# A change to a kernel

A Trainium2 kernel in Tile. Each change is traced through the code before it is run; then its result is given, and at the end why.

## The inputs

From the reference program:

~~~python
D_MODEL = 1024
BATCH = 1
SEQ = 1024
DEPTH = 2
N_HEADS = D_MODEL // 128
QK_NOPE_DIM = 64
QK_ROPE_DIM = 32
QK_HEAD_DIM = QK_NOPE_DIM + QK_ROPE_DIM
V_HEAD_DIM = 64
ATTN_WIDTH = N_HEADS * V_HEAD_DIM
Q_LORA_RANK = D_MODEL // 4
KV_LORA_RANK = D_MODEL // 4
ROPE_THETA = 10000.0
Q_BLOCK = 128
FOURIER_WIDTH = D_MODEL // 2
FOURIER_GROUP_DIM = 128
N_FOURIER_GROUPS = FOURIER_WIDTH // FOURIER_GROUP_DIM
N_BRANCHES = 2
NORM_EPS = 1e-6
IN_WIDTH = (Q_LORA_RANK + KV_LORA_RANK + QK_ROPE_DIM + ATTN_WIDTH
            + 2 * FOURIER_WIDTH + N_BRANCHES * D_MODEL)
DEPTH_2 = 1
D_MIX = D_MODEL
ATT_HEADS = 8
ATT_HEAD_DIM = 64
ATT_WIDTH = ATT_HEADS * ATT_HEAD_DIM
KV_LATENT = 128
IDX_HEADS = 8
IDX_DIM = 32
TOPK_MAX = 256
SSM_WIDTH = D_MIX - ATT_WIDTH
GROUP_CH = 16
N_GROUPS = SSM_WIDTH // GROUP_CH
STATE = 64
DT_MIN = 0.001
DT_MAX = 0.1
LN_EPS = 1e-5
RMS_EPS = 1e-6
DEEPNORM_ALPHA = (2 * DEPTH_2) ** 0.25
DEEPNORM_BETA = (8 * DEPTH_2) ** -0.25
def setup_inputs(seed=0):
    out = dict(first_inputs(seed))
    for name, value in second_inputs(seed + 1).items():
        if name != "x":
            out[name + "_2"] = value
    return out
def setup_inputs(seed=0):
    import zlib
    import numpy as np
    out = dict(_drawn_inputs(seed))
    spreads = {}
    factors = {'norm_g': 4.479,
     'q_latent_g': 8.0,
     'kv_latent_g': 8.0,
     'w_uq': 3.597,
     'w_ukv': 3.25,
     'q_head_g': 8.0,
     'k_head_g': 8.0,
     'w_attn_proj': 3.245,
     'b_merge': 8.0,
     'kv_norm_g_2': 8.0,
     'w_uk_2': 3.288,
     'w_uv_2': 2.678,
     'log_dt_2': 64.0,
     'a_re_2': 64.0,
     'a_im_2': 64.0,
     'b_re_2': 64.0,
     'b_im_2': 64.0,
     'c_re_2': 64.0,
     'c_im_2': 64.0,
     'b_glu_2': 64.0,
     'ln_b_2': 5.699}
    for name, (base, spread) in spreads.items():
        noise = np.random.default_rng([zlib.crc32(name.encode()), seed]).standard_normal(out[name].shape)
        drawn = base * np.exp(spread * noise) if base else spread * noise
        out[name] = __import__('jax').numpy.asarray(drawn.astype(out[name].dtype))
    for name, factor in factors.items():
        out[name] = (out[name] * factor).astype(out[name].dtype)
    return out
~~~

## The kernel

This version passes the check below. Parts that the changes do not touch are left out, as marked.

~~~python
import math
from contextlib import ExitStack
import numpy as np
import concourse.bass as bass
import concourse.tile as tile
from concourse import mybir
from concourse._compat import with_exitstack
from concourse.masks import make_identity
F32 = mybir.dt.float32
F32R = mybir.dt.float32r
I32 = mybir.dt.int32
BF16 = mybir.dt.bfloat16
U16 = mybir.dt.uint16
AF = mybir.ActivationFunctionType
OP = mybir.AluOpType
AX = mybir.AxisListType
S = 1024
D = 1024
NT = 8
H = 8
DK = 96
LAYERS = 2
NSLOT = 44
NMID = 9
TICK = 3.0
S5WAIT = 8
EARLY = 3
DIRECT = 2
PREF = 48
ORDER = (2, 3, 6, 7, 0, 1, 4, 5)
def _round12(a):
    b = np.ascontiguousarray(a, np.float32).view(np.uint32).astype(np.uint64)
    b = ((b + 0x7FF + ((b >> 12) & 1)) >> 12) << 12
    return b.astype(np.uint32).view(np.float32)
C_HI, C_LO, C_CF, C_SF, C_COS, C_SIN, C_ALT, C_END = 0, 2048, 4096, 4224, 4352, 4608, 4864, 5120
def shape_tables():
    t = np.arange(256)
    r = np.arange(256)
    kinds = []
    for fn, odd in ((np.cos, 0), (np.cos, 1), (np.sin, 0), (np.sin, 1)):
        ph = (t[:, None] * (2 * r[None, :] + odd)) % 1024
        kinds.append(fn(2 * np.pi * ph / 1024).astype(np.float32))
    dft = np.stack(kinds).reshape(4, 2, 128, 256).transpose(2, 0, 1, 3).reshape(128, 2048)
    hi = _round12(dft)
    lo = dft - hi
    c = np.arange(128)
    ph = 2 * np.pi * ((c[:, None] * c[None, :]) % 128) / 128
    sc = 1.0 / math.sqrt(S * 128)
    cf = (np.cos(ph) * sc).astype(np.float32)
    sf = (np.sin(ph) * sc).astype(np.float32)
    inv = np.float32(10000.0) ** (-np.arange(16, dtype=np.float32) / np.float32(16))
    ang = np.arange(S, dtype=np.float32)[:, None] * inv[None, :]
    cos = np.cos(ang.astype(np.float64)).astype(np.float32)
    sin = np.sin(ang.astype(np.float64)).astype(np.float32)
    cos2 = np.concatenate([cos, cos], 1).reshape(8, 128, 32).transpose(1, 0, 2).reshape(128, 256)
    sin2 = np.concatenate([-sin, sin], 1).reshape(8, 128, 32).transpose(1, 0, 2).reshape(128, 256)
    alt = np.broadcast_to(np.where(np.arange(256) % 2 == 0, 1.0, -1.0).astype(np.float32), (128, 256))
    return np.ascontiguousarray(np.concatenate([hi, lo, cf, sf, cos2, sin2, alt], 1), np.float32)
class Weights:
    def __init__(self, k):
        self.k = k
        self.chunks = []
        self.loaded = self.cut = self.used = 0
        self.raw = {}
        self.parts = {}
        self.on_act, self.depth = False, 3
    def add(self, *subs):
        self.chunks.append(subs)
    def load(self, upto):
        k = self.k
        while self.loaded < min(upto, len(self.chunks)):
            n = self.loaded
            self.raw[n] = []
            for shape, dmas in self.chunks[n]:
                t = k.s([128] + list(shape), F32, "wraw")
                for dst, src in dmas:
                    k.nc.sync.dma_start(dst(t), src)
                self.raw[n].append(t)
            self.loaded += 1
# ... lines 80 to 95 left out
    def get(self):
        n = self.used
        self.split(n + 1)
        self.load(n + self.depth)
        self.used += 1
        return self.parts.pop(n)
    def ahead(self):
        self.split(self.used + 1)
    def take(self):
        n = self.used
        self.load(n + 1)
        self.used = self.cut = n + 1
        self.load(n + self.depth)
        return self.raw.pop(n)
class Kernel:
    def __init__(self, ctx, tc, a, out):
        self.ctx, self.tc, self.a, self.out = ctx, tc, a, out
        self.nc = tc.nc
        e = ctx.enter_context
        self.cp = e(tc.tile_pool(name="consts", bufs=1))
        self.wp = e(tc.tile_pool(name="work", bufs=1))
        self.pp = e(tc.tile_pool(name="psum", bufs=1, space=bass.MemoryType.PSUM))
        self.dp = e(tc.tile_pool(name="spill", bufs=1, space=bass.MemoryType.DRAM))
        self.n = 0
        self.W = Weights(self)
    def nm(self, name):
        self.n += 1
        return f"{name}_{self.n}"
    def s(self, shape, dt=F32, name="s"):
        return self.wp.tile(shape, dt, tag="s", bufs=NSLOT, name=self.nm(name))
    def m(self, shape, dt=F32, name="m"):
        return self.wp.tile(shape, dt, tag="m", bufs=NMID, name=self.nm(name))
    def sm(self, shape, dt=F32, name="sm"):
        return self.wp.tile(shape, dt, tag="sm", bufs=24, name=self.nm(name))
    def c(self, shape, dt=F32, name="c"):
        return self.cp.tile(shape, dt, name=self.nm(name))
    def A(self, shape, dt=F32):
        return self.pp.tile(shape, dt, tag="A", bufs=2, name=self.nm("pA"))
    def B(self, shape, dt=F32):
        return self.pp.tile(shape, dt, tag="B", bufs=4, name=self.nm("pB"))
    def dram(self, shape, name):
        return self.dp.tile(shape, F32, name=self.nm(name))
# ... lines 138 to 145 left out
        for _ in range(3):
# ... lines 147 to 155 left out
    def split_ps(self, hi, lo, ps):
        self.nc.scalar.activation(hi, ps, AF.Copy)
        self.nc.vector.tensor_tensor(lo, ps, hi.bitcast(F32), op=OP.subtract)
    def mm3(self, ps, terms, first=True, last=True):
        mm = []
        for sh, sl, mh, ml in terms:
            mm += [(sh, mh), (sh, ml), (sl, mh)]
        for i, (st, mv) in enumerate(mm):
            self.nc.tensor.matmul(ps, st, mv, start=first and i == 0, stop=last and i == len(mm) - 1)
    def setup(self):
        nc, a = self.nc, self.a
        self.ident = self.c([128, 128])
        make_identity(nc, self.ident)
        self.identr = self.c([128, 128], F32R)
        nc.vector.tensor_copy(self.identr, self.ident)
        self.hT = None
# ... lines 172 to 183 left out
        at = 0
# ... lines 185 to 217 left out
    def bcast(self, dst, vec, n):
        self.nc.sync.dma_start(dst, bass.AP(tensor=vec.tensor, offset=vec.offset, ap=[[0, 128], [1, n]]))
    def column(self, name, i, n=128):
        j = self.col[name] + i
        return self.cols[:n, j:j + 1]
    def wsub(self, src, k0, nk, c0, nc_):
        ap = src.rearrange("(k p) n -> p k n", p=128)[:, k0:k0 + nk, c0:c0 + nc_]
        return ([nk, nc_], [(lambda t: t, ap)])
    def wsub2(self, src, k0, nk, c0, c1):
        v = src.rearrange("(k p) n -> p k n", p=128)
        return ([nk, 2, 128], [(lambda t, j=j: t[:, :, j, :], v[:, k0:k0 + nk, c:c + 128])
                               for j, c in enumerate((c0, c1))])
# ... lines 230 to 243 left out
        for _ in range(2):
            for c in range(4):
                W.add(self.wsub(a["w_out"][l], 0, 4, 256 * c, 256), self.wsub(a["w_out"][l], 4, 4, 256 * c, 256))
    def act_tiles(self, name):
        return [[[None, None] for _ in range(2)] for _ in range(4)]
    def new_half(self, T, half, name):
        for p in range(4):
            T[p][half] = (self.s([128, 2, 512], F32R, name + "h"), self.s([128, 2, 512], F32R, name + "l"))
    def hT_at(self, T, kt, tok0, n):
        half, o = divmod(tok0, 512)
        hi, lo = T[kt // 2][half]
        return hi[:, kt % 2, o:o + n], lo[:, kt % 2, o:o + n]
    def norm_a(self, l, xs, spread=False):
        nc = self.nc
        ss = self.sm([128, 2])
# ... lines 259 to 282 left out
    def fm(self, T, parts, c0, half):
        ps = self.B([128, 512])
        terms = []
        kt = 0
        for hi, lo in parts:
            for k in range(hi.shape[1]):
                mh, ml = self.hT_at(T, kt, 512 * half, 512)
                terms.append((hi[:, k, c0:c0 + 128], lo[:, k, c0:c0 + 128], mh, ml))
                kt += 1
        self.mm3(ps, terms)
        return ps
    def tm(self, ps, T, parts, tok0, c0=None, n=None):
        terms = []
        kt = 0
        for hi, lo in parts:
            for k in range(hi.shape[1]):
                sh, sl = self.hT_at(T, kt, tok0, 128)
                terms.append((sh, sl, hi[:, k, :], lo[:, k, :]))
                kt += 1
        self.mm3(ps, terms)
    def stage_p1(self, l, T):
# ... lines 304 to 314 left out
        def post(half, cs, ss):
            r = self.rstd(ss, [4, 2], 1.0 / 256, 1e-6)
            cn = []
            for j in range(4):
                c = cs[j]
                for b in range(2):
                    sl = slice(256 * b, 256 * b + 256)
                    nc.vector.scalar_tensor_tensor(c[:, sl], c[:, sl], r[:, j, b:b + 1], latg[:, sl],
                                                   op0=OP.mult, op1=OP.mult)
                cn.append(c)
            return [(2 * half, cn[0:2]), (2 * half + 1, cn[2:4])]
        def trans(pair, cn):
            half, o = pair // 2, 256 * (pair % 2)
            for b, store in ((0, self.cqT), (1, self.ckvT)):
                if pair % 2 == 0:
                    store[half] = self.s([128, 2, 512], F32, "cT")
                ps = self.B([128, 2, 256])
                for k in range(2):
                    for j in range(2):
                        nc.tensor.transpose(ps[:, k, 128 * j:128 * j + 128],
                                            cn[j][:, 256 * b + 128 * k:256 * b + 128 * k + 128], self.ident)
                c = store[half]
                nc.scalar.activation(c[:, :, o:o + 256], ps, AF.Copy)
                if pair % 2 == 1:
                    d = self.dram([128, 1024], "cd")
                    nc.sync.dma_start(d, c.rearrange("p a b -> p (a b)"))
                    store[half] = d
        for half in range(2):
            ss = self.sm([128, 4, 2])
            cs = []
            for j in range(4):
                t = 4 * half + j
                if j % 2 == 0:
                    cpair = self.s([128, 2, 512], F32, "c")
                c = cpair[:, j % 2]
                p1 = self.B([128, 256])
                self.tm(p1, T, wq, 128 * t)
                nc.scalar.activation(c[:, 0:256], p1, AF.Square, accum_out=ss[:, j, 0:1])
                nc.scalar.activation(c[:, 0:256], p1, AF.Copy)
                p2 = self.B([128, 288])
                self.tm(p2, T, wkv, 128 * t)
                nc.scalar.activation(c[:, 256:512], p2[:, 0:256], AF.Square, accum_out=ss[:, j, 1:2])
                nc.scalar.activation(c[:, 256:512], p2[:, 0:256], AF.Copy)
                nc.scalar.activation(self.kpe[:, t, :], p2[:, 256:288], AF.Square, accum_out=ssk[:, t:t + 1])
                nc.scalar.activation(self.kpe[:, t, :], p2[:, 256:288], AF.Copy)
                cs.append(c)
                self.tick()
            if half == 0:
                self.W.ahead()
            for p in pend:
                trans(*p)
            pend = post(half, cs, ss)
            if half == 0:
                for f in self.rest:
                    f()
        self.p1_tail = lambda: [trans(*p) for p in pend]
    def rope_tables(self, l):
        nc, a = self.nc, self.a
        out = {}
        for name, f in (("q_head_g", DK ** -0.5), ("k_head_g", 1.0)):
            g = self.sm([128, 64])
            v = a[name][l]
            for o, lo, n in ((0, 64, 32), (32, 80, 16), (48, 64, 16)):
                self.nc.sync.dma_start(g[:, o:o + n], bass.AP(tensor=v.tensor, offset=v.offset + lo, ap=[[0, 128], [1, n]]))
            t = self.m([128, 2, 8, 32], F32, "rope")
            for j in range(2):
                nc.vector.scalar_tensor_tensor(t[:, j], self.rope[:, j], f,
                                               g[:, None, 32 * j:32 * j + 32].to_broadcast([128, 8, 32]),
                                               op0=OP.mult, op1=OP.mult)
            out[name[0]] = t
        return out
    def stage_fourier(self, l, T):
        nc = self.nc
        tabs = []
        for base in (C_HI, C_LO):
            row = []
            for j in range(2):
                t = self.s([128, 2, 2, 256], F32R, "dft")
                nc.gpsimd.dma_start(t.rearrange("p a b c -> p (a b c)"),
                                    self.a["tables"][:, base + 1024 * j:base + 1024 * j + 1024])
                row.append(t)
            tabs.append(row)
        def tab(part, kind, tt):
            return tabs[part][kind // 2][:, kind % 2, tt, :]
        self.Gd = []
        pend = []
        def dft(g, yh, yl, sp, zs):
            p1 = self.B([128, 512])
            p2 = self.B([128, 512])
            for ps, kinds in ((p1, (0, 1)), (p2, (2, 3))):
                for i, kind in enumerate(kinds):
                    self.mm3(ps[:, 256 * i:256 * i + 256],
                             [(yh[:, tt, kind, :], yl[:, tt, kind, :], tab(0, kind, tt), tab(1, kind, tt))
                              for tt in range(2)])
            p2s = self.m([128, 512], F32, "p2s")
            nc.scalar.activation(p2s[:, 0:256], p2[:, 0:256], AF.Copy)
            nc.vector.scalar_tensor_tensor(p2s[:, 256:512], self.alt, sp[:, 2:3], p2[:, 256:512], op0=OP.mult, op1=OP.add)
            p1e = self.m([128, 256], F32, "p1e")
            nc.vector.scalar_tensor_tensor(p1e, self.alt, sp[:, 0:1], p1[:, 0:256], op0=OP.mult, op1=OP.add)
            f = self.s([128, 1024], F32, "f")
            nc.vector.tensor_tensor(f[:, 0:512:2], p1e, p2s[:, 0:256], op=OP.subtract)
            nc.vector.tensor_tensor(f[:, 1:512:2], p1[:, 256:512], p2s[:, 256:512], op=OP.subtract)
            nc.vector.tensor_tensor(f[:, 1022:512:-2], p1e[:, 1:256], p2s[:, 1:256], op=OP.add)
            nc.vector.tensor_tensor(f[:, 1023:512:-2], p1[:, 256:512], p2s[:, 256:512], op=OP.add)
            nc.vector.tensor_copy(f[:, 512:513], sp[:, 1:2])
            G = self.s([128, 1024], F32, "G")
            nc.vector.tensor_tensor(G, f, zs, op=OP.mult)
            d = self.dram([128, 1024], "Gd")
            nc.sync.dma_start(d, G)
            self.Gd.append(d)
        for g in range(4):
            parts = [(h.rearrange("p k a b -> p k (a b)"), lo.rearrange("p k a b -> p k (a b)")) for h, lo in self.W.get()]
            u = self.s([128, 1024], F32, "u")
            for half in range(2):
                ps = self.fm(T, parts, 0, half)
                nc.scalar.activation(u[:, 512 * half:512 * half + 512], ps, AF.Copy)
                self.tick()
            if g == 0:
                self.p1_tail()
            upm = self.s([128, 2, 512], F32, "upm")
            rev = u[:, 1023:512:-1]
            nc.vector.tensor_tensor(upm[:, 0, 1:512], u[:, 1:512], rev, op=OP.add)
            nc.vector.tensor_tensor(upm[:, 1, 1:512], u[:, 1:512], rev, op=OP.subtract)
            fo = self.s([128, 4, 256], F32, "fold")
            pv, mv = upm[:, 0], upm[:, 1]
            nc.vector.tensor_tensor(fo[:, 0, 0:1], u[:, 0:1], u[:, 512:513], op=OP.add)
            nc.vector.tensor_tensor(fo[:, 1, 0:1], u[:, 0:1], u[:, 512:513], op=OP.subtract)
            nc.vector.memset(fo[:, 2:4, 0:1], 0.0)
            nc.vector.tensor_tensor(fo[:, 0, 1:256], pv[:, 1:256], pv[:, 511:256:-1], op=OP.add)
            nc.vector.tensor_tensor(fo[:, 1, 1:256], pv[:, 1:256], pv[:, 511:256:-1], op=OP.subtract)
            nc.vector.tensor_tensor(fo[:, 2, 1:256], mv[:, 1:256], mv[:, 511:256:-1], op=OP.subtract)
            nc.vector.tensor_tensor(fo[:, 3, 1:256], mv[:, 1:256], mv[:, 511:256:-1], op=OP.add)
            zs = self.s([128, 1024], F32, "zs")
            v = self.sm([128, 3])
            acc = self.sm([128, 1])
            nc.vector.scalar_tensor_tensor(zs[:, 0:256], fo[:, 0, :], 1.0, self.alt, op0=OP.mult, op1=OP.mult, accum_out=acc)
            nc.vector.tensor_copy(v[:, 0:1], pv[:, 256:257])
            nc.vector.tensor_tensor(v[:, 1:2], acc, pv[:, 256:257], op=OP.add)
            nc.vector.tensor_copy(v[:, 2:3], mv[:, 256:257])
            for half in range(2):
                ps = self.fm(T, parts, 128, half)
                z = zs[:, 512 * half:512 * half + 512]
                nc.scalar.activation(z, ps, AF.Sigmoid)
                nc.vector.tensor_tensor(z, ps, z, op=OP.mult)
                if half == 0:
                    if g < 3:
                        self.W.ahead()
                    if pend:
                        dft(*pend.pop())
                self.tick()
            py = self.A([128, 2, 4, 128])
            for tt in range(2):
                for kind in range(4):
                    nc.tensor.matmul(py[:, tt, kind, :], fo[:, kind, 128 * tt:128 * tt + 128],
                                     self.cf[:, 128 * (kind // 2):128 * (kind // 2) + 128], start=True, stop=True)
            px = self.B([128, 4])
            nc.tensor.matmul(px[:, 0:2], self.cf[:, 0:128], v[:, 0:2], start=True, stop=True)
            nc.tensor.matmul(px[:, 2:3], self.cf[:, 128:256], v[:, 2:3], start=True, stop=True)
            sp = self.sm([128, 3])
            nc.scalar.activation(sp, px[:, 0:3], AF.Copy)
            yh = self.s([128, 2, 4, 128], F32R, "yh")
            yl = self.s([128, 2, 4, 128], F32R, "yl")
            self.split_ps(yh, yl, py)
            self.tick()
            pend.append((g, yh, yl, sp, zs))
        self.fourier_tail = lambda: dft(*pend.pop())
    def combos(self, T):
        nc = self.nc
        self.X = {"00": [T[p][0] for p in (0, 1)], "10": [T[p][0] for p in (2, 3)], "11": [T[p][1] for p in (2, 3)],
                  "t1": [], "t2": [], "t3": [], "t4": []}
        sub, add = OP.subtract, OP.add
        def f(x):
            return x.bitcast(F32)
        def split(name, x):
            hi, lo = self.s([128, 2, 512], F32R, "xh"), self.s([128, 2, 512], F32R, "xl")
            nc.scalar.activation(hi, x, AF.Copy)
            nc.vector.tensor_tensor(lo, x, f(hi), op=sub)
            self.X[name].append((hi, lo))
        def tile():
            return self.s([128, 2, 512], F32, "xt")
        for p in range(2):
            (ah, al), (bh, bl) = T[p]
            (ch, cl), (dh, dl) = T[p + 2]
            v, g = nc.vector, nc.gpsimd
            t1, e = tile(), tile()
            v.tensor_tensor(t1, f(bh), f(ah), op=sub)
            g.tensor_tensor(e, f(bl), f(al), op=sub)
            yield
            v.tensor_tensor(t1, t1, e, op=add)
            split("t1", t1)
            yield
            t3, e = tile(), tile()
            v.tensor_tensor(t3, f(dh), f(bh), op=sub)
            g.tensor_tensor(e, f(dl), f(bl), op=sub)
            yield
            v.tensor_tensor(t3, t3, e, op=add)
            split("t3", t3)
            yield
            v.tensor_tensor(t1, f(dh), t1, op=sub)
            v.tensor_tensor(t1, t1, f(dl), op=add)
            split("t2", t1)
            yield
            v.tensor_tensor(t1, f(ch), t1, op=sub)
            v.tensor_tensor(t1, t1, f(cl), op=add)
            split("t4", t1)
            yield
    def stage_gates(self, l, T):
        nc = self.nc
        X = self.X
        self.Za, self.Gate = [], []
        sub, add = OP.subtract, OP.add
        def split(x):
            t = self.s([128, 2, 4, 128], F32R, "wp")
            nc.scalar.activation(t[:, 0], x, AF.Copy)
            nc.vector.tensor_tensor(t[:, 1], x, t[:, 0].bitcast(F32), op=sub)
            return t
# ... lines 531 to 545 left out
        def product(ps, w, name, first):
            x = X[name]
            n = 0
            for p in range(2):
                hi, lo = x[p]
                for k in range(2):
                    for a, b in ((0, hi), (0, lo), (1, hi)):
                        nc.tensor.matmul(ps, w[:, a, 2 * p + k, :], b[:, k, :], start=bool(first) and n == 0, stop=n == 11,
                                         skip_group_check=True)
                        n += 1
# ... lines 556 to 560 left out
            def act(j, h, src=None):
                oh = o[j][:, h]
                if i >= 2:
                    nc.scalar.activation(oh, oh if src is None else src, AF.Sigmoid,
                                         bias=self.column("b_merge", 16 * l + 2 * (i - 2) + j))
                elif src is None:
                    sg = self.s(list(oh.shape), F32, "sg")
                    nc.scalar.activation(sg, oh, AF.Sigmoid)
                    nc.gpsimd.tensor_tensor(oh, oh, sg, op=OP.mult)
                else:
                    nc.scalar.activation(oh, src, AF.Sigmoid)
                    nc.vector.tensor_tensor(oh, src, oh, op=OP.mult)
            def done(j):
                d = self.dram([128, 1024], "gd")
                nc.sync.dma_start(d, o[j])
                (self.Za if i < 2 else self.Gate).append(d)
            def put(j, h, bk, u):
                nc.vector.tensor_tensor(o[j][:, h], u, bank[bk], op=add)
# ... lines 579 to 601 left out
        def make(upto):
            while len(made) < min(upto, len(steps)):
                i, n = steps[len(made)]
                if n == 0:
                    gens[i] = weights()
                made.append(next(gens[i]))
        make(2)
        for s, (i, n) in enumerate(steps):
# ... lines 610 to 663 left out
        def fin_kv():
            s2 = self.sm([128, 8, 8])
            nc.gpsimd.tensor_tensor(s2, ssv, self.ssk[:, :, None].to_broadcast([128, 8, 8]), op=OP.add)
            rr = self.rstd(s2, [8, 8], 1.0 / DK, 1e-6, nc.vector)
            for t in range(NT):
                k = self.k[t]
                r = rr[:, t, :, None]
                nc.vector.tensor_tensor(k[:, :, 0:64], k[:, :, 0:64], r.to_broadcast([128, 8, 64]), op=OP.mult)
                nc.vector.tensor_tensor(k[:, :, 64:96], kr[:, t:t + 1, :].to_broadcast([128, 8, 32]),
                                        r.to_broadcast([128, 8, 32]), op=OP.mult)
# ... lines 674 to 686 left out
        def fin_q(half):
            for t in range(4 * half, 4 * half + 4):
                q = self.q[t]
                cq = tabs["q"][:, 0, t:t + 1, :].to_broadcast([128, 8, 32])
                sq_ = tabs["q"][:, 1, t:t + 1, :]
                tm = self.m([128, 8, 32], F32, "qrt")
                p = nc.gpsimd
                p.tensor_tensor(tm[:, :, 0:16], q[:, :, 80:96], sq_[:, :, 0:16].to_broadcast([128, 8, 16]), op=OP.mult)
                p.tensor_tensor(tm[:, :, 16:32], q[:, :, 64:80], sq_[:, :, 16:32].to_broadcast([128, 8, 16]), op=OP.mult)
                p.tensor_tensor(q[:, :, 64:96], q[:, :, 64:96], cq, op=OP.mult)
                p.tensor_tensor(q[:, :, 64:96], q[:, :, 64:96], tm, op=OP.add)
# ... lines 698 to 708 left out
    def stage_attention(self, l):
# ... lines 710 to 713 left out
        def head_t(h, what, half):
            src, g = (self.q, gq) if what == "q" else (self.k, gk)
            if half == 0:
                qk[h, what] = (self.s([96, 1024], F32R, what + "Th"), self.s([96, 1024], F32R, what + "Tl"))
            hi, lo = qk[h, what]
            ps = self.B([128, 512])
            for j in range(4):
                nc.tensor.transpose(ps[:96, 128 * j:128 * j + 128], src[4 * half + j][:, h, :], self.ident)
            sl = slice(512 * half, 512 * half + 512)
            nc.scalar.activation(hi[:, sl], ps[:96, :], AF.Copy, scale=g)
            nc.vector.scalar_tensor_tensor(lo[:, sl], ps[:96, :], g, hi[:, sl].bitcast(F32), op0=OP.mult, op1=OP.subtract)
        vh = {}
        def pair_v(hp):
            ts = [self.s([128, 4, 2, 128], F32R, "vh") for _ in range(2)]
            for t in range(NT):
                src = self.v[t][hp // 2][:, 2 * (hp % 2):2 * (hp % 2) + 2, :]
                dst = ts[t // 4][:, t % 4]
                nc.scalar.activation(dst[:, :, 0:64], src, AF.Copy)
                nc.gpsimd.tensor_tensor(dst[:, :, 64:128], src, dst[:, :, 0:64].bitcast(F32), op=OP.subtract)
            vh[hp] = ts
# ... lines 734 to 750 left out
        def trans(h, qt):
            p = st.pop((h, qt))
            if qt % 2 == 0:
                pt[h, qt // 2] = [(self.s([128, 4, 256], F32R, "pth"), self.s([128, 4, 256], F32R, "ptl")) for _ in range(2)]
            o = 128 * (qt % 2)
            for j in range(2):
                ps = self.B([128, 4, 128])
                for i in range(4):
                    kt = 4 * j + i
                    nc.tensor.transpose(ps[:, i, :], p[:, 128 * kt:128 * kt + 128], self.ident)
                hi, lo = pt[h, qt // 2][j]
                self.split_ps(hi[:, :, o:o + 128], lo[:, :, o:o + 128], ps)
# ... lines 763 to 776 left out
        def pair_end(hp):
            rec = self.sm([128, 8, 2])
            nc.vector.reciprocal(rec, self.rs[hp])
            wide = self.s([128, 8, 2, 64], F32, "wide")
            nc.gpsimd.tensor_copy(wide, rec[:, :, :, None].to_broadcast([128, 8, 2, 64]))
            za = self.s([128, 1024], F32, "za")
            nc.sync.dma_start(za, self.Za[hp])
            return lambda: pair_fin(hp, wide, za)
# ... lines 785 to 807 left out
        for i in range(len(steps) + 4):
# ... lines 809 to 832 left out
            if ends and (i >= ends[0][0] or i == len(steps) + 3):
                ends.pop(0)[1]()
    def load_split(self, d, name, pool=False):
        r = self.s([128, 1024], F32, name)
        self.nc.sync.dma_start(r, d)
        return self.split_sb(r, name, pool)
    def split_sb(self, r, name, pool=False):
        hi = self.s([128, 1024], F32R, name + "h")
        lo = self.s([128, 1024], F32R, name + "l")
        if pool:
            self.nc.gpsimd.tensor_copy(hi, r)
        else:
            self.nc.scalar.activation(hi, r, AF.Copy)
        (self.nc.gpsimd if pool else self.nc.vector).tensor_tensor(lo, r, hi.bitcast(F32), op=OP.subtract)
        return hi, lo
    def stage_merge(self, l):
        nc = self.nc
        G = self.G
        O = [self.load_split(d, "O") for d in self.Oz[:3]]
        O.append(self.split_sb(self.Oz[3], "O"))
        M = self.act_tiles("m")
# ... lines 854 to 899 left out
                            d = self.dram([128, 1024], "xd")
                            nc.sync.dma_start(d, xs[jj])
                            xd.append(d)
                        pend.append(nxt(t // 2, xs[j - 1:j + 1]))
                    if half == 1 and c == 0 and j < 2:
                        pend.pop(0)()
        self.x_src = xd
        self.rest = pend
    def gain_row(self, l):
        self.ng = self.s([128, 1024], F32, "ng")
        self.bcast(self.ng, self.a["norm_g"][l], 1024)
    def first(self):
        T = self.act_tiles("h")
        self.setup()
        self.x_src = [self.a["x"][0][128 * t:128 * t + 128, :] for t in range(NT)]
        xs = []
        for t in range(NT):
            x = self.s([128, 1024], F32, "x")
            self.nc.sync.dma_start(x, self.x_src[t])
            xs.append(x)
            if t == 1:
                self.gain_row(0)
            if t == 4:
                self.W.load(1)
        self.W.load(2)
        self.W.on_act = True
        norm = [self.norm_a(0, xs[2 * pair:2 * pair + 2], True) for pair in range(2)]
        self.to_features(T, 0, norm[0], "h")
        self.W.split(1)
        self.to_features(T, 1, norm[1], "h")
        norm += [self.norm_a(0, xs[2 * pair:2 * pair + 2], True) for pair in range(2, 4)]
        self.rest = [lambda pair=pair: self.to_features(T, pair, norm[pair], "h") for pair in range(2, 4)]
        self.W.split(2)
        self.W.on_act = False
        self.setup_rest()
        return T
    def layer(self, l, T, last):
        self.side = self.s5_prep() if l == 0 else None
        self.stage_p1(l, T)
        if l == 1:
            self.side = self.s5_more()
        self.stage_fourier(l, T)
        while self.side is not None:
            self.tick()
        for _ in self.combos(T):
            pass
        self.stage_gates(l, T)
        self.stage_qkv(l)
        self.stage_attention(l)
        M = self.stage_merge(l)
        T2 = self.act_tiles("h")
        if not last:
            self.gain_row(l + 1)
        def nxt(pair, xs):
            hs = list(xs) if last else self.norm_a(l + 1, xs)
            return lambda: self.to_features(T2, pair, hs, "h")
        self.stage_out(l, M, nxt)
        return T2
    def block2_weights(self):
        W, a = self.W, self.a
        w = a["w_in_2"][0]
        W.add(*[self.wsub(w, k, 2, 512, 424) for k in (0, 2, 4, 6)])
        for c0 in (1448, 1704, 0, 256, 936, 1192, 1960, 2216):
            W.add(self.wsub(w, 0, 4, c0, 256), self.wsub(w, 4, 4, c0, 256))
        for i in range(4):
            W.add(self.wsub2(a["w_glu_2"][0], 0, 4, 128 * i, 512 + 128 * i))
        for c in range(4):
            W.add(self.wsub(a["w_out_2"][0], 0, 4, 256 * c, 256), self.wsub(a["w_out_2"][0], 4, 4, 256 * c, 256))
    def exact_exp(self, eng, x, n):
        nc = self.nc
        xc, t, r, q, m, y = (self.sm([128, n]) for _ in range(6))
        big = 12582912.0
        eng.tensor_scalar(xc, x, -87.0, 88.0, op0=OP.max, op1=OP.min)
        eng.tensor_scalar(t, xc, 1.4426950408889634, big, op0=OP.mult, op1=OP.add)
        eng.tensor_scalar(t, t, -big, None, op0=OP.add)
        eng.scalar_tensor_tensor(r, t, -0.693359375, xc, op0=OP.mult, op1=OP.add)
        eng.scalar_tensor_tensor(r, t, 2.12194440e-4, r, op0=OP.mult, op1=OP.add)
        eng.tensor_scalar(q, r, 1.0 / 5040, None, op0=OP.mult)
        yield
        for c in (1.0 / 720, 1.0 / 120, 1.0 / 24, 1.0 / 6, 0.5, 1.0):
            eng.scalar_tensor_tensor(q, q, c, r, op0=OP.add, op1=OP.mult)
        eng.tensor_scalar(m.bitcast(I32), t, 127.0, 8388608.0, op0=OP.add, op1=OP.mult)
        eng.scalar_tensor_tensor(y, q, 1.0, m, op0=OP.add, op1=OP.mult)
        eng.tensor_scalar(m, x, -87.0, None, op0=OP.is_ge)
        eng.tensor_tensor(y, y, m, op=OP.mult)
        yield
        return y
    def cmul(self, eng, or_, oi, ar, ai, br, bi, t1, t2):
        eng.tensor_tensor(t1, ar, br, op=OP.mult)
        eng.tensor_tensor(t2, ai, bi, op=OP.mult)
        eng.tensor_tensor(or_, t1, t2, op=OP.subtract)
        eng.tensor_tensor(t1, ar, bi, op=OP.mult)
        eng.tensor_tensor(t2, ai, br, op=OP.mult)
        eng.tensor_tensor(oi, t1, t2, op=OP.add)
    def s5_params(self):
# ... lines 995 to 1015 left out
        L = self.sm([128, 3, 16], F32, "L")
        nc.scalar.activation(L, ps, AF.Copy)
        BC = self.s([128, 2, 2, 16, 16], F32, "BC")
        BB, C = BC[:, 0], BC[:, 1]
# ... lines 1020 to 1048 left out
        P = self.m([128, 2, 16, 9], F32, "P")
# ... lines 1050 to 1105 left out
    def s5_quarter(self, Q, eng):
# ... lines 1107 to 1111 left out
        def wide(x, axis):
            return (x[:, :, None, :] if axis == 2 else x[:, :, :, None]).to_broadcast(sh)
        CA = self.s([128, 2, 4, 8, 16], F32, "CA")
# ... lines 1115 to 1117 left out
        V = self.s([128, 2, 4, 8, 16], F32, "VW")
        self.cmul(eng, V[:, 0], V[:, 1], wide(BB[:, 0, gs], 2), wide(BB[:, 1, gs], 2),
                  wide(P[:, 0, gs, 7::-1], 3), wide(P[:, 1, gs, 7::-1], 3), tmp[:, 0], tmp[:, 1])
        E = self.s([128, 2, 4, 128], F32, "E")
# ... lines 1122 to 1134 left out
        def pe():
            vt = self.s([128, 2, 4, 128], F32, "Vt")
            for i in range(2):
                ps = self.B([128, 4, 128])
                for g in range(4):
                    nc.tensor.transpose(ps[:, g, :], V[:, i, g].rearrange("p s c -> p (s c)"), self.ident)
                nc.scalar.activation(vt[:, i], ps, AF.Copy)
            nc.sync.dma_start(self.s5Vd[Q], vt.rearrange("p a b c -> p (a b c)"))
            K = self.s([32, 4, 15, 16], F32, "K")
            nc.gpsimd.memset(K[:, :, 0:7, :], 0.0)
            ps = self.B([32, 4, 8, 16])
            for g in range(4):
                for r, rhs in ((slice(0, 1), lambda i: C[:, i, 4 * Q + g, :]),
                               (slice(1, 8), lambda i: CA[:, i, g, 0:7, :].rearrange("p t c -> p (t c)"))):
                    for i in range(2):
                        nc.tensor.matmul(ps[:, g, r, :].rearrange("p t c -> p (t c)"),
                                         Bd[:, i, 4 * Q + g].rearrange("p b c -> p (b c)"), rhs(i), start=i == 0, stop=i == 1)
            nc.scalar.activation(K[:, :, 7:15, :], ps, AF.Copy)
            nc.sync.dma_start(self.s5Kd[Q].rearrange("(a b) c t d -> (b c) a (t d)", b=2),
                              K.rearrange("p a t d -> p a (t d)"))
        return pe
    def s5_prep(self):
        nc = self.nc
        yield from self.s5_params()
        yield from self.s5_quarters(0, 2)
        P, _, Bd, C = self.s5
        self.s5_kept = []
        for t, n in ((P, 288), (self.s5_bc, 1024), (Bd, 1024)):
            d = self.dram([128, n], "s5p")
            nc.sync.dma_start(d, self.flat(t))
            self.s5_kept.append(d)
    def s5_more(self):
        nc = self.nc
        P = self.m([128, 2, 16, 9], F32, "P")
        BC = self.s([128, 2, 2, 16, 16], F32, "BC")
        Bd = self.s([128, 2, 16, 2, 16], F32, "Bd")
        for t, d in zip((P, BC, Bd), self.s5_kept):
            nc.sync.dma_start(self.flat(t), d)
        self.s5 = (P, BC[:, 0], Bd, BC[:, 1])
        yield
        yield from self.s5_quarters(2, 4)
    def flat(self, t):
        names = "abcde"[:len(t.shape) - 1]
        return t.rearrange("p %s -> p (%s)" % (" ".join(names), " ".join(names)))
    def s5_quarters(self, lo, hi):
        for q in range(lo, hi):
            pe = self.s5_quarter(q, self.nc.gpsimd)
            for _ in range(S5WAIT):
                yield
            pe()
            yield
    def tick(self):
        if self.side is not None and next(self.side, 1) is not None:
            self.side = None
    def stage_index(self, T):
        nc = self.nc
        wp = self.W.get()
        self.W.ahead()
        sc = 32.0 ** -0.5
        self.wi = self.sm([128, 8, 8], F32, "wi")
        craw = self.s([128, 8, 128], F32, "craw")
        ss = self.sm([128, 8])
        self.qiT, kst = [], []
        self.kiT = self.s([96, 1024], F32R, "kiT")
        pend = []
        def post(t, qs, ks):
            ps = self.A([96, 8, 128], F32R)
            for h in range(8):
                nc.tensor.transpose(ps[:, h, :], qs[:, h, :], self.identr)
            if t >= 2:
                q = self.s([96, 8, 128], F32R, "qiT")
                nc.scalar.activation(q, ps.bitcast(F32), AF.Copy)
                self.qiT.append(q)
            kst.append(ks)
            if t % 4 == 3:
                pk = self.B([96, 4, 128], F32R)
                for j in range(4):
                    nc.tensor.transpose(pk[:, j, :], kst[t - 3 + j], self.identr)
                nc.vector.tensor_copy(self.kiT[:, 128 * (t - 3):128 * t + 128], pk.rearrange("p a b -> p (a b)").bitcast(F32))
        for t in range(NT):
            ps = self.B([128, 424])
            self.tm(ps, T, wp, 128 * t)
            nc.scalar.activation(craw[:, t, :], ps[:, 0:128], AF.Square, accum_out=ss[:, t:t + 1])
            nc.scalar.activation(craw[:, t, :], ps[:, 0:128], AF.Copy)
            qs = self.s([128, 8, 96], F32R, "qs")
            pq = ps[:, 128:384].rearrange("p (h d) -> p h d", h=8)
            for o in (0, 32):
                nc.scalar.activation(qs[:, :, o:o + 32], pq, AF.Copy, scale=sc)
            nc.vector.scalar_tensor_tensor(qs[:, :, 64:96], pq, sc, qs[:, :, 0:32].bitcast(F32), op0=OP.mult, op1=OP.subtract)
            ks = self.s([128, 96], F32R, "ks")
            for o in (0, 64):
                nc.scalar.activation(ks[:, o:o + 32], ps[:, 384:416], AF.Copy)
            nc.vector.tensor_tensor(ks[:, 32:64], ps[:, 384:416], ks[:, 0:32].bitcast(F32), op=OP.subtract)
            nc.scalar.activation(self.wi[:, t, :], ps[:, 416:424], AF.Copy, scale=8.0 ** -0.5)
            pend.append((t, qs, ks))
            if len(pend) > 1:
                post(*pend.pop(0))
            if t == 2:
                self.W.ahead()
            if t == 3:
                for f in self.rest:
                    f()
        post(*pend.pop(0))
        r = self.rstd(ss, 8, 1.0 / 128, 1e-6)
        self.cn = craw
        for t in range(NT):
            nc.vector.scalar_tensor_tensor(craw[:, t, :], craw[:, t, :], r[:, t:t + 1], self.kvg, op0=OP.mult, op1=OP.mult)
    @staticmethod
    def chunks(w):
        out, o = [], 0
        while o < w:
            n = min(512, w - o)
            out.append((o, max(n, 256)))
            o += 512
        return out
# ... lines 1250 to 1271 left out
    def topk(self):
# ... lines 1273 to 1292 left out
        def flip(i, j):
            nc.scalar.activation(sc[j], sc[j], AF.Copy, scale=sgn[:, i:i + 1])
            v.tensor_tensor(sc[j][:, ws[i] - 128:ws[i]], sc[j][:, ws[i] - 128:ws[i]], self.cap, op=OP.min)
# ... lines 1296 to 1349 left out
        for i, j in enumerate(js):
# ... lines 1351 to 1359 left out
            yield 2.4 * w / 1024
    def stage_proj2(self, T, i, tick):
            nc = self.nc
            parts = self.W.get()
            kind = i // 2
            for j in range(2):
# ... lines 1366 to 1369 left out
                for half in range(2):
# ... lines 1371 to 1385 left out
                    if j == 0 and half == 0:
                        self.W.ahead()
                    tick()
                for x in (qs if kind == 1 else [o]):
                    d = self.dram([128, 1024], "pd")
                    nc.sync.dma_start(d, x.bitcast(F32) if kind == 1 else x)
                    (self.Ud, self.Qd, self.Ad, self.Sd)[kind].append(d)
    def stage_s5(self, T, tick):
# ... lines 1394 to 1397 left out
        def front(Q):
            st = {}
            for n, d in (("v", self.s5Vd[Q]), ("e", self.s5Ed[Q])):
                st[n] = self.s([128, 1024], F32, "s5" + n)
                nc.sync.dma_start(st[n], d)
            U = st["U"] = self.s([128, 8, 128], F32, "U")
            uv = self.Ud[Q].rearrange("(g c) (s k) -> s c g k", c=16, s=8)
            for s in range(8):
                nc.sync.dma_start(U[16 * s:16 * s + 16], uv[s])
            return st
        def back(st, Q):
            st["c"] = self.s([128, 1024], F32, "s5c")
            nc.sync.dma_start(st["c"], self.s5Cd[Q])
            W = st["W"] = self.s([128, 8, 8, 16], F32, "Wl")
            kv = self.s5Kd[Q].rearrange("g c t d -> c g t d")
            for s in range(8):
                nc.sync.dma_start(W[16 * s:16 * s + 16].rearrange("p g t d -> p g (t d)"),
                                  kv[:, :, 7 - s:15 - s, :].rearrange("c g t d -> c g (t d)"))
        def vgemm(st):
            ps = self.A([128, 2, 4, 128])
            vt = st["v"].rearrange("p (i g m) -> p i g m", i=2, g=4)
            for i in range(2):
                for g in range(4):
                    for b in range(2):
                        nc.tensor.matmul(ps[64 * b:64 * b + 64, i, g, :], vt[:, i, g, 64 * b:64 * b + 64],
                                         st["U"][:, 2 * g + b, :], start=True, stop=True)
            v = self.s([128, 2, 512], F32, "v5")
            nc.scalar.activation(v, ps.rearrange("p i g k -> p i (g k)"), AF.Copy)
            st["vv"] = v
        def scan(st, Q):
# ... lines 1428 to 1445 left out
            X = v.rearrange("p i (g k) -> p i g k", g=4)
# ... lines 1447 to 1452 left out
        def out(st, Q):
            ps = self.A([128, 2, 4, 128])
            ca = st["c"].rearrange("p (i g m) -> p i g m", i=2, g=4)
            for gg in range(4):
                for b in range(2):
                    sl = slice(64 * b, 64 * b + 64)
                    g = 2 * gg + b
                    nc.tensor.matmul(ps[:, b, gg, :], st["W"][:, g].rearrange("p t d -> p (t d)"), st["U"][:, g, :],
                                     start=True, stop=False)
                    for i in range(2):
                        nc.tensor.matmul(ps[:, b, gg, :], ca[sl, i, gg, :], st["X"][sl, i, gg, :], start=False, stop=i == 1)
            y = st["a"].rearrange("p i (g k) -> p (i g) k", k=128)
            nc.scalar.activation(y.rearrange("p (a b) k -> p b a k", b=2), ps, AF.Copy)
# ... lines 1466 to 1471 left out
        def skip(f):
            y, u = self.s([128, 1024], F32, "yl"), self.s([128, 1024], F32, "ul")
            nc.sync.dma_start(u, self.Ud[f])
            nc.sync.dma_start(y, self.Yd[f])
            nc.vector.scalar_tensor_tensor(y, u, self.column("d_skip_2", f), y, op0=OP.mult, op1=OP.add)
            ys.append(y)
            tick()
        def gelu(f):
            y = ys[f]
            nc.scalar.activation(y, y, AF.Gelu_apprx_tanh)
            hi, lo = self.s([128, 1024], F32R, "Yh"), self.s([128, 1024], F32R, "Yl")
            nc.scalar.activation(hi, y, AF.Copy)
            nc.vector.tensor_tensor(lo, y, hi.bitcast(F32), op=OP.subtract)
            Y.append((hi, lo))
            tick()
        sts = {}
        for i in range(8):
            if i == 7:
                self.dsa_prep()
            self.stage_proj2(T, i, tick)
            Q = i - 1
            if 0 <= Q < 4:
# ... lines 1494 to 1507 left out
        for i in range(4):
# ... lines 1509 to 1513 left out
            for half in range(2):
# ... lines 1515 to 1517 left out
                for b in (1, 0):
# ... lines 1519 to 1525 left out
                    if half == 0 and b == 1:
                        self.W.ahead()
                    tick()
                nc.vector.scalar_tensor_tensor(ov[:, :, nat], pss[1], self.column("b_glu_2", i), g, op0=OP.add, op1=OP.mult)
            nc.vector.tensor_tensor(o, o, gs, op=OP.mult)
# ... lines 1531 to 1585 left out
    def stage_dsa(self):
# ... lines 1587 to 1589 left out
        def query(h):
            qs[h] = self.s([128, 1024], F32R, "q")
            nc.gpsimd.dma_start(qs[h], self.Qd[h])
        def score(h, j):
# ... lines 1594 to 1598 left out
            for o, n in self.chunks(w):
                nc.tensor.matmul(ps[:, o:o + n], qs[h][:, c], hi[:, o:o + n], start=True, stop=False)
                nc.tensor.matmul(ps[:, o:o + n], qs[h][rows, c], lo[rows, o:o + n], start=False, stop=True)
            nm = self.sm([128, 1])
            p = self.s([128, w], F32, "p")
# ... lines 1604 to 1696 left out
    def stage_final(self):
# ... lines 1698 to 1700 left out
        M = {k: self.Md[k] if isinstance(self.Md[k], tuple) else self.load_split(self.Md[k], "M") for k in order}
# ... lines 1702 to 1712 left out
        W = []
        def product(t, c):
            ps = self.B([128, 256])
            terms = []
            for k in order:
                wh, wl = W[c][k // 4]
                terms.append((M[k][0][:, 128 * t:128 * t + 128], M[k][1][:, 128 * t:128 * t + 128],
                              wh[:, k % 4, :], wl[:, k % 4, :]))
            self.mm3(ps, terms)
            xc = xs[t][:, 256 * c:256 * c + 256]
            nc.vector.scalar_tensor_tensor(xc, xc, alpha, ps, op0=OP.mult, op1=OP.add, accum_out=sums[t][:, c:c + 1])
# ... lines 1724 to 1753 left out
    def block2(self, T):
# ... lines 1755 to 1760 left out
        debt = [0.0]
        def tick(us=TICK):
            debt[0] += us
            while debt[0] > 0:
                c = next(gen, None)
                if c is None:
                    debt[0] = -1e9
                    break
                debt[0] -= c
        self.stage_s5(T, tick)
        for _ in gen:
            pass
        self.W.on_act, self.W.depth = False, 3
        self.stage_dsa()
        self.stage_final()
    def run(self):
        for l in range(LAYERS):
            self.layer_weights(l)
        self.block2_weights()
        T = self.first()
        for l in range(LAYERS):
            T = self.layer(l, T, l == LAYERS - 1)
        self.block2(T)
@with_exitstack
def hybrid_kernel(ctx: ExitStack, tc: tile.TileContext, args, out):
    k = Kernel(ctx, tc, args, out)
    k.run()
_INS = ["x", "norm_g", "w_in", "q_latent_g", "kv_latent_g", "w_uq", "w_ukv", "q_head_g", "k_head_g", "w_attn_proj",
        "w_fourier_proj", "b_merge", "w_out", "w_in_2", "kv_norm_g_2", "w_uk_2", "w_uv_2", "log_dt_2", "a_re_2", "a_im_2",
        "b_re_2", "b_im_2", "c_re_2", "c_im_2", "d_skip_2", "w_glu_2", "b_glu_2", "w_out_2", "ln_g_2", "ln_b_2"]
def kernel(**inputs):
# ... lines 1792 to 1795 left out
    from concourse.bass_utils import run_bass_kernel_spmd as _run
    nc = _bacc.Bacc("TRN2", target_bir_lowering=False, num_devices=1)
    arrays, args = {}, {}
    for name in _INS + ["tables"]:
        a = shape_tables() if name == "tables" else _np.ascontiguousarray(inputs[name])
        arrays[f"in_{name}_dram"] = a
        args[name] = nc.dram_tensor(f"in_{name}_dram", a.shape, _mybir.dt.from_np(a.dtype), kind="ExternalInput").ap()
    out = nc.dram_tensor("out_0_dram", (1, S, D), _mybir.dt.float32, kind="ExternalOutput").ap()
# ... lines 1804 to 1808 left out
~~~

## The check

Each version is built for the chip and then run in the instruction-level simulator with its race detector on. The run must end, and the outputs must be finite and agree with the reference within bounds. A version can fail by a data race, a semaphore race, a deadlock, NaN or inf, wrong values, a read of memory that it has not written, or a refusal by the build. The simulator fills memory that was never written with NaN and refuses most reads of bytes that still belong to an earlier tile. Tile gives a tile its slot at its first write; tiles of one tag take their slots in the order in which the code first writes them, while other ready work may be reordered; a deadlock over slots is found when the kernel is built. The race detector takes semaphore waits and drains, with what follows from them, as order. Queue order serves between TensorE's matmuls and transposes, except in the row-tile case below; on another engine it does not order a compute instruction's write after an earlier compute instruction's read, whatever the distance. It also counts as data races, when nothing orders them, two engines on one PSUM bank and 32-partition quadrant, reads included; two matmuls from different row tiles of one tiling mode into one bank and quadrant; and two Pool instructions in which different Q7 cores both read or both write the same 16 partitions, the cores being counted from each operand's start partition. A wait on an engine's compute instruction covers its earlier compute instructions. Most reads of SBUF or PSUM bytes last written under another tensor's name are refused, padding included.

## Change 1, to the kernel above

~~~diff
--- before.py
+++ after.py
@@ -23,7 +23,9 @@
 NSLOT = 44
 NMID = 9
 TICK = 3.0
-S5WAIT = 8
+S5WAIT = 4
+P1T = 2
+MIXG = 1
 EARLY = 3
 DIRECT = 2
 PREF = 48
@@ -358,7 +360,8 @@
                 nc.scalar.activation(self.kpe[:, t, :], p2[:, 256:288], AF.Square, accum_out=ssk[:, t:t + 1])
                 nc.scalar.activation(self.kpe[:, t, :], p2[:, 256:288], AF.Copy)
                 cs.append(c)
-                self.tick()
+                for _ in range(P1T):
+                    self.tick()
             if half == 0:
                 self.W.ahead()
             for p in pend:
@@ -428,7 +431,7 @@
             for half in range(2):
                 ps = self.fm(T, parts, 0, half)
                 nc.scalar.activation(u[:, 512 * half:512 * half + 512], ps, AF.Copy)
-                self.tick()
+                self.tick(g >= MIXG)
             if g == 0:
                 self.p1_tail()
             upm = self.s([128, 2, 512], F32, "upm")
@@ -461,7 +464,7 @@
                         self.W.ahead()
                     if pend:
                         dft(*pend.pop())
-                self.tick()
+                self.tick(g >= MIXG)
             py = self.A([128, 2, 4, 128])
             for tt in range(2):
                 for kind in range(4):
@@ -475,7 +478,7 @@
             yh = self.s([128, 2, 4, 128], F32R, "yh")
             yl = self.s([128, 2, 4, 128], F32R, "yl")
             self.split_ps(yh, yl, py)
-            self.tick()
+            self.tick(g >= MIXG)
             pend.append((g, yh, yl, sp, zs))
         self.fourier_tail = lambda: dft(*pend.pop())
     def combos(self, T):
@@ -938,10 +941,11 @@
         self.stage_p1(l, T)
         if l == 1:
             self.side = self.s5_more()
+        self.mix = self.combos(T)
         self.stage_fourier(l, T)
         while self.side is not None:
             self.tick()
-        for _ in self.combos(T):
+        for _ in self.mix:
             pass
         self.stage_gates(l, T)
         self.stage_qkv(l)
@@ -1183,7 +1187,9 @@
                 yield
             pe()
             yield
-    def tick(self):
+    def tick(self, mix=False):
+        if mix:
+            next(self.mix, None)
         if self.side is not None and next(self.side, 1) is not None:
             self.side = None
     def stage_index(self, T):
~~~

### Trace

1. Hunks in order.
 - Constants: `S5WAIT` 8 to 4; new `P1T = 2`, `MIXG = 1`. These change yields only.
 - `stage_p1`: two `self.tick()` per token tile instead of one, 16 instead of 8.
 - `stage_fourier`: all five ticks per group become `self.tick(g >= MIXG)`.
 - `layer`: `self.mix = self.combos(T)` is made before `stage_fourier`; the remainder is drained by `for _ in self.mix`.
 - `tick(mix)`: runs `next(self.mix, None)` before the side generator. The tag touched is "s" (`NSLOT = 44`), through the `xt`, `xh`, `xl` tiles.

2. Generator mechanics. `combos` is lazy: `self.X = {...}` runs at the first `next`, in group 1. `stage_gates` reads `self.X` later, and 15 mixed ticks (groups 1, 2, 3 times five) precede it. Each `p` has six yields, so twelve calls do all the work and call 13 ends it. A further `next(self.mix, None)` returns None harmlessly. `tick` in `stage_p1` passes no mix, so layer 0 never reads an unset `self.mix`. Closed.

3. Side generator. `next(self.side, 1) is not None` clears the side only at exhaustion. The wait of 4 yields between `s5_quarter` and `pe()` changes the trace order; `pe` reads V, CA, C, Bd, all written earlier in the code, and Tile orders those reads. No data question there.

4. Does the moved `combos` read T before it is written? T is filled by `rest`, run inside `stage_p1` (`for f in self.rest: f()` at half 0), and the first mixed call is in group 1. Operands are in SBUF, the same instructions as before, and no PSUM operand reaches Pool. Closed by program order and Tile's tracking.

5. Slots. A slot of tag "s" is 1024 floats, 4 KiB; 44 of them are 176 KiB, so the tag cannot have 8 KiB slots within the about 208 KiB that the Trainium skill's SBUF page gives as usable. Hence each [128, 2, 512] tile is one slot. Long-lived through `stage_fourier`:
 - T: 4 pairs x 2 halves x (hi, lo) = 16, all read by `fm` in every group through group 3.
 - dft tables: 2 x 2 = 4, read until `fourier_tail`.
 - group weights: 8 k-tiles x 256 columns, 2 tiles hi and 2 lo = 4. The body of `split` is left out; its tag is taken as "s", since 4 KiB tiles do not suit the small tags.

6. What `combos` adds, by call number. 1: `t1`, `e`. 2: xh, xl of "t1". 3: `t3`, `e`. 4: xh, xl of "t3". 5: xh, xl of "t2". 6: xh, xl of "t4". Calls 7 to 12 repeat this for p = 1. Group 1 makes calls 1-5, group 2 calls 6-10, group 3 calls 11-15. All `X` pairs stay live until `stage_gates`. Before the diff none of these existed while a group was running.

7. First mixed group. At group 1, X grows from 0 to 6 with `t1`. Fixed 16 + 4, weights 4, pending `yh`, `yl`, `zs` 3, raws 4, `u`, and temporaries 2 give 34, the s5 tiles apart, leaving room for the group's own tiles. In layer 0 the s5 tiles BC, Bd, CA and V, and in layer 1 these and E, are live as well, which makes it tight; part of `s5_quarter` is left out, so that total is not formed.

8. Middle group. In group 2, just after the first write of its `zs`: T 16, tables 4, X 8, `t1` and `e` 2, weights 4, raws 4, pending 3, `upm`, `fo`, `zs` 3 = 44. Can it move on? `e` is freed by the add in call 8, which needs no new slot; `upm` is freed by the `v` copies; `fo` by the `py` matmuls; the pending `yh`, `yl` by the dft matmuls into B. So group 2 gets past, with the limit reached.

9. Last group, raws. `get` does `self.split(n + 1)` then `self.load(n + self.depth)` with `depth` 3. At group 3 the chunks n+1 and n+2 are therefore loaded raw, ahead of `u`. They belong to the gates; `if g < 3: self.W.ahead()` means nothing in group 3 cuts them. Their definition in `layer_weights` is left out; a 1024-row by 256-column chunk, as in the printed chunks, has 2 raw tiles, so 4 slots.

10. Last group, before the first write of `u`:
 - T 16, tables 4: 20.
 - X after call 10: 8 for p = 0, plus "t1" and "t3" for p = 1, 4: 32.
 - `t1` of p = 1, needed by calls 11 and 12: 33.
 - weights of group 3: 37.
 - pending `yh`, `yl`, `zs` of group 2: 40.
 - raws: 44.
 `u` is the 45th tile.

11. Can something later run early and free a slot? First writes in tag "s" keep code order, so `u` comes before every xh, xl, `upm`, `f`, `G`. TensorE work only needs B banks, `bufs=4`, in the order u half 0, u half 1, z half 0, p1, p2, z half 1.
 - The two u banks are released only by the `activation` into `u`, which needs the slot.
 - z half 0 and p1 fill the other two. p2 waits for a bank, so kinds 2 and 3 of `yh`, `yl` are still unread and those tiles stay.
 - z half 1 is behind p2, so the four weight tiles and T half 1 stay.
 - `t1` is read by calls 11 and 12, where "t2" needs an xh after `u` before the next in-place write of `t1`.
 - `zs` of group 2 is read by `G`, after `u`.
 - The raws are cut or taken in `stage_gates`, whose new tiles come after.
 Nothing releases a slot; `u` waits for work that waits for `u`.

12. Does the old code avoid this count? There X is 0 during group 3, so 31 are live before `u`, the s5 tiles apart. When `combos` ran afterwards the group weights, `u` and the fold tiles were gone: T 16, X 16, tables 4, pending 3 and raws 4 are 43, less the T half-1 tiles of pairs 0 and 1 released on the way. That explains how 44 sufficed.

13. Weighing. Values, ordering and operand legality close. The slot count at group 3 in layer 0 meets 45 against 44 with a circular wait, and the build looks for just that. The remaining uncertainty is the hidden raw size of the gate chunks: with 2 fewer raw slots, `u` would fit and TensorE could free more. The forecast is a deadlock over tag "s" found at build.

Verdict before the run: it deadlocks (chance of passing: 22 in 100).

### Result

The version deadlocked.

~~~text
DeadlockException: Deadlock detected!
Tile u_381_2031 (needed by I-2057, InstActivation from kernel.py::433) is waiting for a slot of tag 's' of pool 'work' (bufs=44); all of that tag's slots are held by dft_253_1250, dft_254_1252, dft_255_1254, dft_256_1256, hh_173_745, hh_175_747, hh_177_749, hh_179_751, hh_45_167, hh_47_169, hh_49_171, hh_51_173, hl_174_746, hl_176_748, hl_178_750, hl_180_752, hl_46_168, hl_48_170, hl_50_172, hl_52_174, whi_356_1919, whi_358_1923, wlo_357_1920, wlo_359_1924, wraw_341_1807, wraw_342_1809, wraw_379_2027, wraw_380_2029, xh_302_1608, xh_324_1738, xh_336_1797, xh_345_1840, xh_367_1969, xh_377_2023,  [cut]
Tile pB_395_2142 (needed by I-2155, InstMatmult from kernel.py::166) is waiting for a slot of tag 'B' of pool 'psum' (bufs=4); all of that tag's slots are held by pB_382_2032, pB_385_2064, pB_393_2114, pB_394_2141.
If the tiles on a line above must be live at the same time, raise bufs= for their tag or give some of them another tag.
  line 1810, in kernel: with _tile.TileContext(nc, schedule_with_timeline_sim=True) as tc:
~~~

## Trying a fix

Step 10 found it. `u_381_2031` is group 3's `u`; the holders include four `dft`, sixteen `hh`/`hl`, four `whi`/`wlo` and four `wraw`. The cut remainder fits step 10's 44. `MIXG = 1` puts ten `combos` calls before it; starting one group later keeps the interleaving but leaves only five.

~~~diff
--- before.py
+++ after.py
@@ -26,5 +26,5 @@
 S5WAIT = 4
 P1T = 2
-MIXG = 1
+MIXG = 2
 EARLY = 3
 DIRECT = 2
~~~

Before group 3's `u`, X holds six tiles instead of twelve: 38 slots, so `u` is the 39th. After calls 6 and 7, `fo` reaches 44; `u` then leaves for `zs`, and `upm` for `f`. The dft matmuls free `yh` and `yl`. In layer 1 the side generator ends on group 2's second tick. The risk is that zero-slack peak, or a left-out tile in `stage_gates`; passing looks likely. Chance of passing: 77 in 100.

The patched version passed the check.

The pass confirms that starting the mixed calls in group 2 leaves a slot for group 3's `u`, and that the forecast's full peak is not a deadlock. The patched version was not run on a chip. It cures the fault: five `combos` calls precede that write. It gives up the interleaving in group 1, and two working calls of `combos` now run after the Fourier stage.

## Why change 1 failed

The rule is that a tile waits at its first write until one of its tag's `bufs` slots is free, and that the build refuses a wait which nothing can end; the check and the message state it. Before the change `combos` ran after the Fourier stage, so no X tile was live at group 3's `u`: 31 were held there by the trace's count, any s5 tiles still live apart.

On a chip. The build stops while the instructions are being ordered, so no program exists and nothing reaches a chip.

The trace in hindsight. Steps 10 and 11 decided it: the full tag before `u`, and the circle through the B banks, match the message's two lines.

Step 9 is false in "At group 3 the chunks n+1 and n+2 are therefore loaded raw": `load(n + self.depth)` in group 2 had already loaded n+1 (`wraw_341`, `wraw_342`), and group 3 adds n+2 alone (`wraw_379`, `wraw_380`). The four raw slots stand.

Step 1 is false in "These change yields only": `MIXG` sets the group in which `combos` begins to run, and the fix turns on it. Step 4's "T is filled by `rest`" is true of pairs 2 and 3 only: in layer 0 `first` fills pairs 0 and 1 itself, as in `self.to_features(T, 0, norm[0], "h")`. Its conclusion stands, since both come before group 1.

The weights' tag in step 5 and the raw size in step 9 rested on left-out lines; the message bears out both. The trace named no second fault, and the patched version met none.

To carry over. When work that leaves long-lived tiles is interleaved earlier into a loop, count the tag's live slots before each first write in every trip from there on, prefetched raw weights included. At the limit, check whether the work that would free a slot waits, through a PSUM bank as here or in any other way, for that same write.
